# A change to a kernel

A Trainium2 kernel in Tile. Each change is traced through the code before it is run; then its result is given, and at the end why.

## The inputs

From the reference program:

~~~python
D_MODEL = 1024
BATCH = 1
SEQ = 128
DEPTH = 2
DEC_BATCH = 1
DEC_SEQ = 512
PAST_LEN = 128
GRID_W = 64
POS_BASE = 10000.0
EPS = 1e-6
N_MOD = 9
D_FF = 2816
N_HEADS_A = 16
HEAD_DIM_A = 64
D_INNER_A = N_HEADS_A * HEAD_DIM_A
N_GROUPS_A = 2
D_STATE = 128
CONV_A = 5
SSD_CHUNK = 128
D_XBC = D_INNER_A + 2 * N_GROUPS_A * D_STATE
POOL_WINDOWS = (2, 4, 8, 16)
N_POOL_GROUPS = len(POOL_WINDOWS)
POOL_GROUP_DIM = 128
D_POOL = N_POOL_GROUPS * POOL_GROUP_DIM
D_IN_EVEN = D_INNER_A + D_XBC + 2 * N_HEADS_A + D_POOL
D_OUT_EVEN = D_INNER_A + D_POOL
N_HEADS_C = 8
MLP_CHUNK = 128
D_C = 1024
HEAD_DIM_C = D_C // N_HEADS_C
D_D = 1024
CONV_D = 31
D_IN_ODD = 2 * D_C + 2 * D_D
D_OUT_ODD = D_C + D_D
N_EVEN = (DEPTH + 1) // 2
N_ODD = DEPTH // 2
kernel_name = 'hybrid_ssd_pool_gmlp_conformer_diffusion_step'
_first_inputs = setup_inputs
_narrow_inputs = setup_inputs
~~~

The reference program's inputs, by name, type and shape:

~~~text
x_prompt: float32 [1, 128, 1024]
x_sample: float32 [1, 512, 1024]
c: float32 [1, 1024]
state_ssd: float32 [1, 1, 2, 16, 64, 128]
c_ctx: float32 [1024]
w_mod: float32 [2, 1024, 9216]
b_mod: float32 [2, 9216]
norm_g: float32 [2, 3, 1024]
ffn_w_gate: float32 [2, 2, 1024, 2816]
ffn_w_up: float32 [2, 2, 1024, 2816]
ffn_w_down: float32 [2, 2, 2816, 1024]
ev_w_in: float32 [1, 1024, 3104]
ev_conv_w: float32 [1, 5, 1536]
ev_conv_b: float32 [1, 1536]
ev_dt_bias: float32 [1, 2, 16]
ev_a_log: float32 [1, 2, 16]
ev_d_skip: float32 [1, 16]
ev_ssd_norm_g: float32 [1, 1024]
ev_pool_w: float32 [1, 4, 128, 128]
ev_pool_scale: float32 [1, 512]
ev_w_out: float32 [1, 1536, 1024]
od_w_in: float32 [1, 1024, 4096]
od_v_ln_g: float32 [1, 1024]
od_v_ln_b: float32 [1, 1024]
od_sp_w: float32 [1, 8, 128, 128]
od_sp_b: float32 [1, 8, 128]
od_dw_w: float32 [1, 31, 1024]
od_dw_b: float32 [1, 1024]
od_cn_g: float32 [1, 1024]
od_cn_b: float32 [1, 1024]
od_w_out: float32 [1, 2048, 1024]
final_norm_g: float32 [1024]
~~~

## The kernel

This version passes the check below. Parts that the changes do not touch are left out, as marked.

~~~python
from contextlib import ExitStack
import numpy as np
import concourse.bass as bass
import concourse.bacc as bacc
import concourse.tile as tile
from concourse import mybir
from concourse.bass_utils import run_bass_kernel_spmd
F32 = mybir.dt.float32
F32R = mybir.dt.float32r
AF = mybir.ActivationFunctionType
ALU = mybir.AluOpType
PSUM = bass.MemoryType.PSUM
P = 128
D = 1024
KC = 8
T = 640
TH = 320
NP_TOK = 128
NCH = 5
DFF = 2816
NJ = 22
DEPTH = 2
# ... lines 23 to 28 stand in the diff
CONV_A = 5
CONV_D = 31
A, B = 0, 1
SL = (slice(0, TH), slice(TH, T))
SEGS = (((0, 128, 1), (128, 320, 0)), ((320, 640, 0),))
CV = {}
_o = 0
for _n, _w in (("b_mod", 2 * 72), ("norm_g", 2 * 3 * 8), ("final_g", 8), ("ev_cw", 5 * 12), ("ev_cb", 12),
               ("ssd_g", 8), ("pool_s", 4), ("dskip", 8), ("dw_w", 31 * 8), ("dw_b", 8), ("cn_g", 8),
               ("cn_b", 8), ("vln_g", 8), ("vln_b", 8)):
    CV[_n] = _o
    _o += _w
NCV = _o
def build(tc, ap):
    nc = tc.nc
# ... lines 44 to 56 stand in the diff
            return f"{p}_{uid[0]}"
# ... lines 58 to 70 stand in the diff
            return pspool.tile([P, cols], F32, tag="ps", name=nm("ps"))
        cv = cpool.tile([P, NCV], F32, name="cv")
        cst = cpool.tile([P, 3, P], F32, name="cst")
        ident, tri_le, tri_ge = cst[:, 0, :], cst[:, 1, :], cst[:, 2, :]
# ... lines 75 to 77 left out
        mod = cpool.tile([P, DEPTH, NMOD, KC, 2], F32, name="mod")
# ... lines 79 to 81 left out
        def cvc(name, i):
            o = CV[name] + i
            return cv[:, o:o + 1]
# ... lines 85 to 89 left out
        for L in range(DEPTH):
# ... lines 91 to 118 left out
                    add_unit(("ood", m), ap["woo"][m, :, 8 * P:16 * P], 8, 128)
            ffn_units(1)
        loaded = {}
        wpos = [0]
# ... lines 123 to 132 stand in the diff
        def prefetch(i):
            while wpos[0] < len(plan) and wpos[0] <= i:
                load_unit(plan[wpos[0]])
                wpos[0] += 1
        index = {k: i for i, k in enumerate(plan)}
        def W(key):
            prefetch(index[key] + LOOK)
            return loaded[key]
        mst = {}
        def open_mod():
            mst["ctx"] = ExitStack()
            mst["pool"] = mst["ctx"].enter_context(tc.tile_pool(name=nm("modw"), bufs=1, side="right",
                                                                reuse_waits="tile"))
            mst["crow"] = [mst["pool"].tile([P, D], F32, tag=f"crow{i}", name=nm("crow")) for i in range(2)]
            for i, t in enumerate(mst["crow"]):
                nc.scalar.dma_start(out=t, in_=ap["cc"][i].partition_broadcast(P))
# ... lines 149 to 158 stand in the diff
        items = mod_items()
        done = set()
        def mod_item(L, idx, c):
            w = mst["pool"].tile([P, D], F32, tag="wm", name=nm("wm"), bufs=2)
            nc.sync.dma_start(out=w, in_=ap["wm"][L, idx * KC + c])
            for cond in range(2):
                junk = mst["pool"].tile([P, D], mybir.dt.bfloat16, tag="junk", name=nm("junk"), bufs=1)
                V.tensor_tensor_reduce(out=junk, in0=w, in1=mst["crow"][cond], scale=1.0,
# ... lines 167 to 170 left out
                V.tensor_scalar(out=m, in0=m, scalar1=1.0, scalar2=cvc("norm_g", (L * 3 + idx // 3) * 8 + c),
                                op0=ALU.add, op1=ALU.mult)
# ... lines 173 to 184 left out
        def mcol(L, idx, c, cond):
            return mod[:, L, idx, c, cond:cond + 1]
        x = [slab() for _ in range(KC)]
        acc = [None, None]
        def stats(H, src):
            sq = tmp()
            S.activation(out=sq, in_=src, func=AF.Square)
            if acc[H] is None:
                acc[H] = sq
            else:
                V.tensor_add(acc[H], acc[H], sq)
        def finish(H):
            ps = psum()
            TE.matmul(ps[:, :TH], lhsT=ones_d, rhs=acc[H], start=True, stop=True)
            rs = tmp()
            S.activation(out=rs, in_=ps[:, :TH], func=AF.Sqrt, bias=eps_t)
            V.reciprocal(rs, rs)
            acc[H] = None
            return rs
# ... lines 204 to 220 stand in the diff
            TE.matmul(ps, lhsT=wl, rhs=xh, start=False, stop=stop)
        def run_units(H, keys, hnh, hnl, kouter=False, mid=None):
            pss = []
            ws = []
            for key in keys:
                ws.append(W(key))
                pss.append(psum())
            def one(i, k):
                wh, wl = ws[i]
                m = units[keys[i]][2]
                mm3(pss[i][:m, :TH], wh[:, k, :], wl[:, k, :], hnh[k][:, SL[H]], hnl[k][:, SL[H]], k == 0, k == 7)
            if kouter:
                for k in range(8):
                    for i in range(len(keys)):
                        one(i, k)
                    if mid and k in mid:
                        mid[k]()
            else:
                for i in range(len(keys)):
                    for k in range(8):
                        one(i, k)
            return pss
# ... lines 243 to 247 left out
        def out_task(H, m, key, sh, sl, L, gidx, last):
            wh, wl = W(key)
            n = len(sh)
            ps = psum()
            for k in range(n):
                mm3(ps[:, :TH], wh[:, k, :], wl[:, k, :], sh[k][:, SL[H]], sl[k][:, SL[H]], k == 0, k == n - 1)
            x_update(H, m, ps, L, gidx)
            if last:
                stats(H, x[m][:, SL[H]])
        def out_phase(keys, sh, sl, L, gidx, last, nxt=None, lag=3):
# ... lines 258 to 263 left out
            for i in range(8 + lag):
                if i < 8:
                    seq.append((A, i))
                if i >= lag:
                    seq.append((B, i - lag))
            ra = None
            for (H, m) in seq:
# ... lines 271 to 279 stand in the diff
            hnh = [None] * KC
# ... lines 281 to 296 stand in the diff
            hh, hl = {}, {}
            def post(H, j, pg, pu):
                if j not in hh:
                    hh[j] = slab(F32R, "p")
                    hl[j] = slab(F32R, "p")
                sg = tmp()
# ... lines 303 to 317 stand in the diff
                        pg, pu = run_units(H, keys[j], hnh, hnl)
                        post(H, j, pg, pu)
                    pump(3 if (L, f) == (0, 0) else 2)
                if gi < len(GROUPS) - 1:
                    need_mod(L, ig)
                    out_phase([("d", L, f, gi, m) for m in range(8)], [hh[j] for j in range(j0, j1)],
                              [hl[j] for j in range(j0, j1)], L, ig, False)
            def last(nxt):
                j0, j1 = GROUPS[-1]
                out_phase([("d", L, f, len(GROUPS) - 1, m) for m in range(8)], [hh[j] for j in range(j0, j1)],
                          [hl[j] for j in range(j0, j1)], L, ig, True, nxt)
            return last
        def c5(t):
            return t.rearrange("p (c t) -> p c t", t=P)
        def psum5():
            return ((psum(), 0, 3), (psum(), 3, 5))
        def ps5_at(ps, c, rows=slice(0, P)):
            t, c0, _ = ps[0] if c < 3 else ps[1]
            return t[rows, (c - c0) * P:(c - c0 + 1) * P]
        def even(prev):
            first = [("ei", "dt"), ("ei", 0), ("ei", 1), ("ei", 2)]
# ... lines 339 to 345 stand in the diff
            def pad_tile(n, zeros):
                t = ph.tile([P, n], F32, tag="s", name=nm("pad"))
                for a, b in zeros:
                    G.memset(t[:, a:b], 0.0)
                return t
            def fill(H, ps, pad, p0, s0):
                o = SL[H].start
                for (a, b, cond) in SEGS[H]:
# ... lines 354 to 356 left out
            bc = {}
            xs = {}
            z = {}
            def conv_post(H, u, ps):
                if H == A:
                    pads[u] = pad_tile(646, ((0, 2), (130, 132), (644, 646)))
                fill(H, ps, pads[u], 2, 132)
                if H == A:
                    return
                pad = pads.pop(u)
                ci = u + 8 if u < 4 else u - 4
                ac = ph.tile([P, 642], F32, tag="s", name=nm("cacc"))
                V.tensor_scalar(out=ac, in0=pad[:, 0:642], scalar1=cvc("ev_cw", ci), scalar2=cvc("ev_cb", ci),
                                op0=ALU.mult, op1=ALU.add)
                for i in range(1, CONV_A):
                    V.scalar_tensor_tensor(out=ac, in0=pad[:, i:i + 642], scalar=cvc("ev_cw", i * 12 + ci), in1=ac,
                                           op0=ALU.mult, op1=ALU.add)
                o = slab(F32, "p")
                S.activation(out=o[:, 0:128], in_=ac[:, 0:128], func=AF.Silu)
                S.activation(out=o[:, 128:640], in_=ac[:, 130:642], func=AF.Silu)
                if u < 4:
                    bc[u] = o
                else:
                    xs[u - 4] = o
            pooled = {}
            yph, ypl = {}, {}
            def pool_post(H, u, ps):
# ... lines 384 to 391 left out
                lo, hi = 0, 664
                sh = 1
                for step in range(g + 1):
                    nx = ph.tile([P, 664], F32, tag="s", name=nm("pl"))
                    if step == 0:
                        V.tensor_add(nx[:, 1:664], pad[:, 0:663], pad[:, 1:664])
                        lo, hi = 1, 664
                    else:
                        V.tensor_add(nx[:, lo + sh:hi - sh], cur[:, lo:hi - 2 * sh], cur[:, lo + 2 * sh:hi])
                        lo, hi = lo + sh, hi - sh
# ... lines 402 to 409 left out
            def pool_mm(g):
                yph[g] = slab(F32R)
                ypl[g] = slab(F32R)
                for H in (A, B):
                    ps = psum()
                    TE.matmul(ps[:, :TH], lhsT=poolw[:, g, :], rhs=pooled[g][:, SL[H]], start=True, stop=True)
                    t = tmp()
                    S.activation(out=t, in_=ps[:, :TH], func=AF.Copy, scale=cvc("pool_s", g))
                    split(t, yph[g][:, SL[H]], ypl[g][:, SL[H]])
            poolw = big("poolw", [P, 4, P])
            nc.scalar.dma_start(out=poolw, in_=ap["poolw"].rearrange("p (g d) -> p g d", d=P))
            hrow = big("hrow", [P, 2, 32])
            nc.scalar.dma_start(out=hrow, in_=ap["hrow"][0].partition_broadcast(P))
            sel0 = big("sel0", [64, 32])
            nc.scalar.dma_start(out=sel0, in_=ap["sel"])
            sel = big("sel", [64, 32], F32R)
            V.tensor_copy(sel, sel0)
# ... lines 427 to 433 stand in the diff
            wst = big("wst", [P, NCH, 32])
            rows = big("rows", [64, T], F32R)
            def dt_post(H, ps):
                S.copy(dtr[:, SL[H]], ps[:32, :TH])
            def dt_chain():
                ps = psum()
                pv = ps[:, :160].rearrange("p (c h) -> p c h", h=32)
# ... lines 441 to 447 stand in the diff
                V.scalar_tensor_tensor(out=e, in0=v, scalar=-1.0, in1=v, op0=ALU.mult, op1=ALU.max)
                S.activation(out=e, in_=e, func=AF.Exp, scale=-1.0)
                V.tensor_scalar(out=s, in0=e, scalar1=2.0, scalar2=None, op0=ALU.add)
                V.reciprocal(s, s)
                V.tensor_mul(s, s, e)
                V.tensor_mul(s2, s, s)
                V.tensor_scalar(out=q, in0=s2, scalar1=1.0 / 17.0, scalar2=None, op0=ALU.mult)
                for kk in range(7, 0, -1):
                    V.scalar_tensor_tensor(out=q, in0=q, scalar=1.0 / (2 * kk + 1), in1=s2, op0=ALU.add, op1=ALU.mult)
                V.scalar_tensor_tensor(out=q, in0=q, scalar=1.0, in1=s, op0=ALU.add, op1=ALU.mult)
                V.tensor_scalar(out=v, in0=v, scalar1=0.0, scalar2=None, op0=ALU.max)
# ... lines 459 to 465 stand in the diff
                G.memset(ab, 0.0)
                V.tensor_copy(af[:, :, 0:16], a[:, :, 0:16])
                V.tensor_copy(ab[:, :, 16:32], a[:, :, 16:32])
                pc = psum()
                pv = pc[:, :160].rearrange("p (c h) -> p c h", h=32)
                TE.matmul(pc[:, :160], lhsT=tri_le, rhs=af.rearrange("p c h -> p (c h)"), start=True, stop=False)
                TE.matmul(pc[:, :160], lhsT=tri_ge, rhs=ab.rearrange("p c h -> p (c h)"), start=False, stop=True)
                pt = psum()
# ... lines 474 to 485 left out
                for t, c0, c1 in pr:
                    n = (c1 - c0) * P
                    S.copy(rows[0:32, c0 * P:c1 * P], t[0:32, :n])
                    V.tensor_sub(rows[32:64, c0 * P:c1 * P], t[0:32, :n], rows[0:32, c0 * P:c1 * P])
            btok = {}
            sle, sge = {}, {}
            def b_chain(g):
# ... lines 493 to 499 stand in the diff
                ps = psum5()
# ... lines 501 to 507 stand in the diff
                        V.tensor_mul(c5(dst)[:, c0:c1, :], c5(t[:, :n * P]),
                                     tri[:, None, :].to_broadcast([P, n, P]))
            dt_post(A, pa[0])
            for i in range(3):
                conv_post(A, i, pa[1 + i])
            pb = run_units(B, first, hnh, hnl, kouter=True)
# ... lines 514 to 557 stand in the diff
                        TE.matmul(p[:, i * P:(i + 1) * P], lhsT=btok[g][:, c * P:(c + 1) * P],
                                  rhs=xw[:, c * P:(c + 1) * P], start=True, stop=True)
                    pst.append(p)
                fin = ph.tile([P, 2, P], F32, tag="fin", name=nm("fin"), bufs=1)
                for d in range(2):
                    S.copy(fin[:, d, :], pst[d][:, 0:P])
                nc.sync.dma_start(out=ap["ns"][:, :, j * P:(j + 1) * P].rearrange("d n q -> n d q"), in_=fin)
                for i in range(3):
                    for e in range(2):
# ... lines 567 to 637 stand in the diff
                out_phase([("eoa", m) for m in range(8)], yah, yal, 0, 5, True, nxt)
            return last
        def odd(prev):
            first = [("oga", 0), ("ogg", 0), ("oga", 1), ("ogg", 1)]
            hnh, hnl, pa = boundary(first, 1, 4, 3, prev)
# ... lines 643 to 645 left out
            ph = state["pool"]
            def big(name, shape, dt=F32):
                return ph.tile(shape, dt, tag=name, name=nm(name), bufs=1)
# ... lines 649 to 698 left out
            pb = run_units(B, first, hnh, hnl, kouter=True)
# ... lines 700 to 713 left out
            for q in range(2):
                pv = [psum() for _ in range(NCH)]
                for kp in range(4):
                    wh, wl = W(("ov", q, kp))
# ... lines 718 to 750 left out
            for j in range(8):
                us = []
                for H in (A, B):
                    pu, = run_units(H, [("ou", j)], hnh, hnl)
# ... lines 755 to 775 left out
            for H in (A, B):
# ... lines 777 to 785 left out
                rs = finish(H)
                for j in range(8):
                    t = tmp()
                    V.scalar_tensor_tensor(out=t, in0=co[j][:, SL[H]], scalar=cvc("cn_g", j), in1=rs,
                                           op0=ALU.mult, op1=ALU.mult)
                    S.activation(out=t, in_=t, func=AF.Silu, bias=cvc("cn_b", j))
                    split(t, ydh[j][:, SL[H]], ydl[j][:, SL[H]])
# ... lines 793 to 817 stand in the diff
        pv = odd(pv)
        pv = ffn(1, 1, pv)
        def final(H, rs):
            for c in range(KC):
                t = tmp()
                V.scalar_tensor_tensor(out=t, in0=x[c][:, SL[H]], scalar=cvc("final_g", c), in1=rs,
                                       op0=ALU.mult, op1=ALU.mult)
# ... lines 825 to 831 left out
def constants():
# ... lines 833 to 836 left out
    cst = np.concatenate([eye, le, ge], axis=1)
    sel = np.concatenate([np.eye(32, dtype=f), np.eye(32, dtype=f)], axis=0)
# ... lines 839 to 843 left out
    colp = np.concatenate([np.sin(ac), np.cos(ac)], axis=1).astype(f)
    posr = np.ascontiguousarray(rowp.T.reshape(4, P, 8).transpose(1, 0, 2).reshape(P, 32))
    posc = np.ascontiguousarray(colp.T.reshape(4, P, GRID_W).transpose(1, 0, 2).reshape(P, 4 * GRID_W))
    pinv = np.zeros((4, T), f)
    for gi, win in enumerate(POOL_WINDOWS):
        for o, n in ((0, NP_TOK), (NP_TOK, T - NP_TOK)):
            t = np.arange(n)
# ... lines 851 to 857 stand in the diff
    r = {}
    xt = np.concatenate([i["x_prompt"][0], i["x_sample"][0]], axis=0).T
    r["xT"] = c(xt.reshape(KC, P, T).transpose(1, 0, 2))
    for k, n in (("wg", "ffn_w_gate"), ("wu", "ffn_w_up")):
        r[k] = c(i[n].reshape(DEPTH, 2, KC, P, NJ, P).transpose(0, 1, 4, 3, 2, 5).reshape(DEPTH, 2, NJ, P, D))
    r["wd"] = c(i["ffn_w_down"].reshape(DEPTH, 2, NJ, P, KC, P).transpose(0, 1, 4, 3, 2, 5)
                .reshape(DEPTH, 2, KC, P, NJ * P))
# ... lines 865 to 869 left out
    r["wei"] = blocks(np.concatenate([bb, bx, zz, bp], axis=1))
    r["wdt"] = c(bd.reshape(KC, P, 32).transpose(1, 0, 2).reshape(P, 256))
    r["weo"] = blocks(i["ev_w_out"][0])
    w = i["od_w_in"][0]
    r["woi"] = blocks(np.concatenate([w[:, 0:1024], w[:, 2048:4096]], axis=1))
# ... lines 875 to 880 stand in the diff
        chunk_cols(i["ev_conv_w"][0]), chunk_cols(i["ev_conv_b"][0]), chunk_cols(i["ev_ssd_norm_g"][0]),
        chunk_cols(i["ev_pool_scale"][0]), chunk_cols(np.repeat(i["ev_d_skip"][0], 64)),
        chunk_cols(i["od_dw_w"][0]), chunk_cols(i["od_dw_b"][0]), chunk_cols(i["od_cn_g"][0]),
        chunk_cols(i["od_cn_b"][0]), chunk_cols(i["od_v_ln_g"][0]), chunk_cols(i["od_v_ln_b"][0])], axis=1))
    r["hrow"] = c(np.stack([i["ev_dt_bias"][0].reshape(32), i["ev_a_log"][0].reshape(32)], axis=0)[None])
    r["poolw"] = c(i["ev_pool_w"][0].transpose(1, 0, 2).reshape(P, 512))
    r["spw"] = c(i["od_sp_w"][0].transpose(2, 0, 1).reshape(P, 1024))
# ... lines 888 to 904 left out
~~~

## The check

Each version is built for the chip and then run in the instruction-level simulator with its race detector on. The run must end, and the outputs must be finite and agree with the reference within bounds. A version can fail by a data race, a semaphore race, a deadlock, NaN or inf, wrong values, a read of memory that it has not written, or a refusal by the build. The simulator fills memory that was never written with NaN and refuses most reads of bytes that still belong to an earlier tile. Tile gives a tile its slot at its first write; tiles of one tag take their slots in the order in which the code first writes them, while other ready work may be reordered; a deadlock over slots is found when the kernel is built.

## Change 1, to the kernel above

~~~diff
--- before.py
+++ after.py
@@ -23,6 +23,9 @@
 NMOD = 9
 NH = 16
 EPS = 1e-6
+WB = 11
+RB = 3
+PE_TAPS = 4
 GRID_W = 64
 GROUPS = ((0, 8), (8, 15), (15, 22))
 POOL_WINDOWS = (2, 4, 8, 16)
@@ -44,13 +47,13 @@
     V, S, TE, G = nc.vector, nc.scalar, nc.tensor, nc.gpsimd
     ctx = ExitStack()
     with ctx:
-        ctx.enter_context(tc.manual_schedule(engines={mybir.EngineType.PE, mybir.EngineType.SP}))
+        ctx.enter_context(tc.manual_schedule(engines={mybir.EngineType.PE}))
         cpool = ctx.enter_context(tc.tile_pool(name="consts", bufs=1))
         wpool = ctx.enter_context(tc.tile_pool(name="weights", bufs=1))
         spool = ctx.enter_context(tc.tile_pool(name="slabs", bufs=24))
         tpool = ctx.enter_context(tc.tile_pool(name="temps", bufs=8))
         pspool = ctx.enter_context(tc.tile_pool(name="psum", bufs=8, space=PSUM))
-        state = {"pool": None, "ctx": None}
+        state = {"pool": None, "ctx": None, "raw": None}
         uid = [0]
         def nm(p):
             uid[0] += 1
@@ -58,13 +61,15 @@
         def slab(dt=F32, where="s", cols=T):
             pool = spool if where == "s" else state["pool"]
             return pool.tile([P, cols], dt, tag="s", name=nm("slab"))
-        def open_phase(bufs):
+        def open_phase(bufs, raw=False):
             state["ctx"] = ExitStack()
             state["pool"] = state["ctx"].enter_context(tc.tile_pool(name=nm("phase"), bufs=bufs, reuse_waits="tile"))
+            state["raw"] = state["pool"] if raw else None
         def close_phase():
             if state["ctx"] is not None:
                 state["ctx"].close()
                 state["ctx"] = None
+                state["raw"] = None
         def tmp(cols=TH, dt=F32):
             return tpool.tile([P, cols], dt, tag="t", name=nm("tmp"))
         def psum(cols=512):
@@ -123,10 +128,11 @@
         LOOK = 2
         def load_unit(key):
             src, n, m = units[key]
-            raw = wpool.tile([P, n, m], F32, tag="w", name=nm("wr"), bufs=12)
+            rp, rtag, rb = (wpool, "w", WB) if state["raw"] is None else (state["raw"], "raw", RB)
+            raw = rp.tile([P, n, m], F32, tag=rtag, name=nm("wr"), bufs=rb)
             nc.sync.dma_start(out=raw, in_=src.rearrange("p (n m) -> p n m", m=m))
-            hi = wpool.tile([P, n, m], F32R, tag="w", name=nm("wh"), bufs=12)
-            lo = wpool.tile([P, n, m], F32R, tag="w", name=nm("wl"), bufs=12)
+            hi = wpool.tile([P, n, m], F32R, tag="w", name=nm("wh"), bufs=WB)
+            lo = wpool.tile([P, n, m], F32R, tag="w", name=nm("wl"), bufs=WB)
             S.copy(hi, raw)
             V.tensor_sub(lo, raw, hi)
             loaded[key] = (hi, lo)
@@ -149,10 +155,11 @@
                 S.activation(out=t, in_=t, func=AF.Silu)
         def close_mod():
             mst["ctx"].close()
-        open_mod()
         def mod_items():
             for L in range(DEPTH):
                 for idxs in ((0, 1), (2,), (3, 4), (5,), (6, 7), (8,)):
+                    if L == 0 and idxs == (0, 1):
+                        continue
                     for c in range(KC):
                         for idx in idxs:
                             yield L, idx, c
@@ -204,17 +211,16 @@
         def split(src, hi, lo):
             S.copy(hi, src)
             V.tensor_sub(lo, src, hi)
-        def apply_mod(H, rs, L, isc, ish, hnh, hnl):
-            for c in range(KC):
-                t = tmp()
-                o = SL[H].start
-                for (a, b, cond) in SEGS[H]:
-                    V.scalar_tensor_tensor(out=t[:, a - o:b - o], in0=x[c][:, a:b], scalar=mcol(L, isc, c, cond),
-                                           in1=rs[:, a - o:b - o], op0=ALU.mult, op1=ALU.mult)
-                    S.activation(out=hnh[c][:, a:b], in_=t[:, a - o:b - o], func=AF.Identity,
-                                 bias=mcol(L, ish, c, cond))
-                    V.scalar_tensor_tensor(out=hnl[c][:, a:b], in0=t[:, a - o:b - o], scalar=mcol(L, ish, c, cond),
-                                           in1=hnh[c][:, a:b], op0=ALU.add, op1=ALU.subtract)
+        def apply_mod(H, c, rs, L, isc, ish, hnh, hnl):
+            t = tmp()
+            o = SL[H].start
+            for (a, b, cond) in SEGS[H]:
+                V.scalar_tensor_tensor(out=t[:, a - o:b - o], in0=x[c][:, a:b], scalar=mcol(L, isc, c, cond),
+                                       in1=rs[:, a - o:b - o], op0=ALU.mult, op1=ALU.mult)
+                S.activation(out=hnh[c][:, a:b], in_=t[:, a - o:b - o], func=AF.Identity,
+                             bias=mcol(L, ish, c, cond))
+                V.scalar_tensor_tensor(out=hnl[c][:, a:b], in0=t[:, a - o:b - o], scalar=mcol(L, ish, c, cond),
+                                       in1=hnh[c][:, a:b], op0=ALU.add, op1=ALU.subtract)
         def mm3(ps, wh, wl, xh, xl, start, stop):
             TE.matmul(ps, lhsT=wh, rhs=xh, start=start, stop=False)
             TE.matmul(ps, lhsT=wh, rhs=xl, start=False, stop=False)
@@ -271,9 +277,8 @@
                 out_task(H, m, keys[m], sh, sl, L, gidx, True)
                 if H == B and m == 8 - lag:
                     ra = finish(A)
-                    if nxt:
-                        nxt(A, ra)
-            return ra
+            if nxt:
+                nxt(A, ra)
         def boundary(first_keys, L, isc, ish, prev):
             need_mod(L, isc)
             need_mod(L, ish)
@@ -281,16 +286,90 @@
             hnl = [None] * KC
             def nxt(H, rs):
                 if H == A:
+                    prefetch(index[first_keys[-1]])
                     for c in range(KC):
                         hnh[c] = slab(F32R)
                         hnl[c] = slab(F32R)
-                apply_mod(H, rs, L, isc, ish, hnh, hnl)
+                for c in range(KC):
+                    apply_mod(H, c, rs, L, isc, ish, hnh, hnl)
             prev(nxt)
             def mid():
                 nxt(B, finish(B))
             pa = run_units(A, first_keys, hnh, hnl, kouter=True, mid={1: mid})
             close_phase()
             return hnh, hnl, pa
+        def startup(keys):
+            sctx = ExitStack()
+            sp = sctx.enter_context(tc.tile_pool(name="startup", bufs=1, side="right"))
+            ccol = sp.tile([P, 2 * KC], F32, name="ccol")
+            nc.scalar.dma_start(out=ccol, in_=ap["ccol"])
+            posr = sp.tile([P, 4, 8], F32, name="posr")
+            posc = sp.tile([P, 4, 64], F32, name="posc")
+            nc.scalar.dma_start(out=posr, in_=ap["posr"].rearrange("p (c r) -> p c r", r=8))
+            nc.scalar.dma_start(out=posc, in_=ap["posc"].rearrange("p (c r) -> p c r", r=64))
+            nc.scalar.dma_start(out=cv, in_=ap["cvec"])
+            nc.scalar.dma_start(out=cst, in_=ap["cst"].rearrange("p (i t) -> p i t", t=P))
+            msel = sp.tile([P, 2], F32, name="msel")
+            nc.scalar.dma_start(out=msel, in_=ap["msel"])
+            for c in range(KC):
+                nc.sync.dma_start(out=x[c], in_=ap["xT"][:, c, :])
+            wms = []
+            for b in range(4):
+                w = sp.tile([P, KC, 512], F32, name=f"wm0_{b}")
+                nc.sync.dma_start(out=w, in_=ap["wm0"][b].rearrange("p (k m) -> p k m", m=512))
+                wms.append(w)
+                if b == 0:
+                    prefetch(len(keys) - 1)
+            scol = sp.tile([P, KC, 32], F32, name="scol")
+            G.memset(scol, 0.0)
+            S.activation(out=scol[:, :, 0:2], in_=ccol.rearrange("p (k c) -> p k c", c=2), func=AF.Silu)
+            for c in range(KC):
+                v = x[c][:, P:].rearrange("p (r w) -> p r w", w=GRID_W)
+                if c < 4:
+                    V.tensor_add(v, v, posr[:, c, :, None].to_broadcast([P, 8, GRID_W]))
+                else:
+                    V.tensor_add(v, v, posc[:, c - 4:c - 3, :].to_broadcast([P, 8, GRID_W]))
+                for H in (A, B):
+                    stats(H, x[c][:, SL[H]])
+            def block(b):
+                ps = psum()
+                for kk in range(2):
+                    for g in range(4):
+                        k = 4 * kk + g
+                        TE.matmul(ps[32 * g:32 * g + 32, :], lhsT=scol[:, k, :], rhs=wms[b][:, k, :],
+                                  start=(kk == 0), stop=(kk == 1))
+                r = sp.tile([P, 512], F32, tag="r", name=nm("r"), bufs=2)
+                S.copy(r, ps)
+                pt = psum()
+                for q in range(4):
+                    TE.matmul(pt[:, 2 * q:2 * q + 2], lhsT=r[:, q * P:(q + 1) * P], rhs=msel, start=True, stop=True)
+                for q in range(2):
+                    c = 2 * b + q
+                    V.tensor_scalar(out=mod[:, 0, 0, c, :], in0=pt[:, 2 * q:2 * q + 2], scalar1=cvc("b_mod", c),
+                                    scalar2=None, op0=ALU.add)
+                    m = mod[:, 0, 1, c, :]
+                    V.tensor_scalar(out=m, in0=pt[:, 4 + 2 * q:6 + 2 * q], scalar1=cvc("b_mod", KC + c), scalar2=1.0,
+                                    op0=ALU.add, op1=ALU.add)
+                    V.tensor_scalar(out=m, in0=m, scalar1=cvc("norm_g", c), scalar2=None, op0=ALU.mult)
+            rs = {}
+            rs[A] = finish(A)
+            rs[B] = finish(B)
+            hnh = [slab(F32R) for _ in range(KC)]
+            hnl = [slab(F32R) for _ in range(KC)]
+            ws = [W(k) for k in keys]
+            pss = {H: [psum() for _ in keys] for H in (A, B)}
+            for b in range(4):
+                block(b)
+                for c in (2 * b, 2 * b + 1):
+                    for H in (A, B):
+                        apply_mod(H, c, rs[H], 0, 1, 0, hnh, hnl)
+                for c in (2 * b, 2 * b + 1):
+                    for H in (A, B):
+                        for (wh, wl), ps in zip(ws, pss[H]):
+                            mm3(ps[:, :TH], wh[:, c, :], wl[:, c, :], hnh[c][:, SL[H]], hnl[c][:, SL[H]],
+                                c == 0, c == 7)
+            sctx.close()
+            return hnh, hnl, pss
         def ffn(L, f, prev):
             isc, ish, ig = (1, 0, 2) if f == 0 else (7, 6, 8)
             keys = [[("g", L, f, j), ("u", L, f, j)] for j in range(NJ)]
@@ -303,15 +382,25 @@
                 S.activation(out=sg, in_=pg[:, :TH], func=AF.Silu)
                 V.tensor_mul(sg, sg, pu[:, :TH])
                 split(sg, hh[j][:, SL[H]], hl[j][:, SL[H]])
-            hnh, hnl, pa = boundary(keys[0] + keys[1], L, isc, ish, prev)
-            open_phase(16)
-            if (L, f) == (0, 1):
+            if prev is None:
+                hnh, hnl, pss = startup(keys[0] + keys[1][:1])
+                open_phase(16, raw=True)
                 open_mod()
-            post(A, 0, pa[0], pa[1])
-            post(A, 1, pa[2], pa[3])
-            pb = run_units(B, keys[0] + keys[1], hnh, hnl, kouter=True)
-            post(B, 0, pb[0], pb[1])
-            post(B, 1, pb[2], pb[3])
+                for H in (A, B):
+                    post(H, 0, pss[H][0], pss[H][1])
+                for H in (A, B):
+                    pu, = run_units(H, keys[1][1:], hnh, hnl)
+                    post(H, 1, pss[H][2], pu)
+            else:
+                hnh, hnl, pa = boundary(keys[0] + keys[1], L, isc, ish, prev)
+                open_phase(16, raw=True)
+                if (L, f) == (0, 1):
+                    open_mod()
+                post(A, 0, pa[0], pa[1])
+                post(A, 1, pa[2], pa[3])
+                pb = run_units(B, keys[0] + keys[1], hnh, hnl, kouter=True)
+                post(B, 0, pb[0], pb[1])
+                post(B, 1, pb[2], pb[3])
             for gi, (j0, j1) in enumerate(GROUPS):
                 for j in range(max(j0, 2), j1):
                     for H in (A, B):
@@ -339,7 +428,7 @@
             hnh, hnl, pa = boundary(first, 0, 4, 3, prev)
             need_mod(0, 8)
             close_mod()
-            open_phase(25)
+            open_phase(29)
             ph = state["pool"]
             def big(name, shape, dt=F32):
                 return ph.tile(shape, dt, tag=name, name=nm(name), bufs=1)
@@ -427,7 +516,7 @@
             aneg = big("aneg", [P, 32])
             S.activation(out=aneg, in_=hrow[:, 1, :], func=AF.Exp)
             V.tensor_scalar(out=aneg, in0=aneg, scalar1=-1.0, scalar2=None, op0=ALU.mult)
-            dtr = big("dtr", [32, T])
+            dtr = ph.tile([32, T], F32, tag="s", name="dtr")
             dt = big("dt", [P, NCH, 32])
             nfb = big("nfb", [P, NCH, 32])
             dec = big("dec", [P, NCH, 32])
@@ -441,7 +530,7 @@
                 for c in range(NCH):
                     TE.matmul(pv[:, c, :], lhsT=dtr[:, c * P:(c + 1) * P], rhs=ident[:32, :32], start=True, stop=True)
                 def small():
-                    return ph.tile([P, NCH, 32], F32, tag="sm", name=nm("sm"), bufs=6)
+                    return tmp(NCH * 32).rearrange("p (c h) -> p c h", h=32)
                 v, e, s, s2, q = small(), small(), small(), small(), small()
                 bias = hrow[:, 0:1, :].to_broadcast([P, NCH, 32])
                 V.tensor_add(v, pv, bias)
@@ -459,7 +548,7 @@
                 V.scalar_tensor_tensor(out=dt, in0=q, scalar=2.0, in1=v, op0=ALU.mult, op1=ALU.add)
             def cum_chain():
                 def small():
-                    return ph.tile([P, NCH, 32], F32, tag="sm", name=nm("sm"), bufs=6)
+                    return tmp(NCH * 32).rearrange("p (c h) -> p c h", h=32)
                 a, af, ab = small(), small(), small()
                 V.tensor_mul(a, dt, aneg[:, None, :].to_broadcast([P, NCH, 32]))
                 G.memset(af, 0.0)
@@ -493,7 +582,7 @@
                 ps = psum5()
                 for c in range(NCH):
                     TE.matmul(ps5_at(ps, c), lhsT=bc[g][:, c * P:(c + 1) * P], rhs=ident, start=True, stop=True)
-                btok[g] = slab()
+                btok[g] = slab(F32, "p")
                 for t, c0, c1 in ps:
                     S.copy(btok[g][:, c0 * P:c1 * P], t[:, :(c1 - c0) * P])
             def score_chain(g):
@@ -501,7 +590,7 @@
                 for c in range(NCH):
                     TE.matmul(ps5_at(ps, c), lhsT=bc[g][:, c * P:(c + 1) * P], rhs=bc[2 + g][:, c * P:(c + 1) * P],
                               start=True, stop=True)
-                sle[g], sge[g] = slab(), slab()
+                sle[g], sge[g] = slab(F32, "p"), slab(F32, "p")
                 for t, c0, c1 in ps:
                     n = c1 - c0
                     for dst, tri in ((sle[g], tri_le), (sge[g], tri_ge)):
@@ -514,44 +603,50 @@
             dt_post(B, pb[0])
             for i in range(3):
                 conv_post(B, i, pb[1 + i])
-            side = {3: dt_chain, 5: cum_chain}
-            for u in range(3, 24):
+            eop = [("eop", m) for m in range(8)]
+            side = {3: dt_chain, 5: cum_chain, 7: lambda: b_chain(0), 9: lambda: score_chain(0)}
+            for u in range(3, 12):
                 for H in (A, B):
                     ps, = run_units(H, [("ei", u)], hnh, hnl)
-                    if u < 12:
-                        conv_post(H, u, ps)
-                    elif u >= 20:
-                        pool_post(H, u, ps)
-                    else:
-                        if H == A:
-                            z[u - 12] = slab(F32, "p")
-                        S.activation(out=z[u - 12][:, SL[H]], in_=ps[:, :TH], func=AF.Silu)
+                    conv_post(H, u, ps)
                 if u in side:
                     side[u]()
-            for g in range(4):
-                pool_mm(g)
-            b_chain(0)
-            score_chain(0)
-            eop = [("eop", m) for m in range(8)]
-            eop_tasks = [(H, m) for m in range(8) for H in (A, B)]
-            def pair(j):
+            def z_task(H, j):
+                def f():
+                    ps, = run_units(H, [("ei", 12 + j)], hnh, hnl)
+                    if H == A:
+                        z[j] = slab(F32, "p")
+                    S.activation(out=z[j][:, SL[H]], in_=ps[:, :TH], func=AF.Silu)
+                return f
+            def pool_task(H, g):
+                def f():
+                    ps, = run_units(H, [("ei", 20 + g)], hnh, hnl)
+                    pool_post(H, 20 + g, ps)
+                return f
+            fillers = [z_task(H, j) for j in range(8) for H in (A, B)]
+            fillers += [pool_task(H, g) for g in range(4) for H in (A, B)]
+            def fill_one():
+                if fillers:
+                    fillers.pop(0)()
+            xt, hf, hb, yps = {}, {}, {}, {}
+            def tr_part(j):
+                hf[j], hb[j] = slab(F32, "p"), slab(F32, "p")
+                nc.sync.dma_start(out=hf[j][:, P:2 * P], in_=ap["st"][0, :, j * P:(j + 1) * P])
+                nc.sync.dma_start(out=hb[j][:, 4 * P:5 * P], in_=ap["st"][1, :, j * P:(j + 1) * P])
+                ps = psum5()
+                for c in range(NCH):
+                    TE.matmul(ps5_at(ps, c), lhsT=xs[j][:, c * P:(c + 1) * P], rhs=ident, start=True, stop=True)
+                xt[j] = slab(F32, "p")
+                for t, c0, c1 in ps:
+                    S.copy(xt[j][:, c0 * P:c1 * P], t[:, :(c1 - c0) * P])
+            def st_part(j):
                 g = j // 4
-                hs = slice(2 * j, 2 * j + 2)
-                hf, hb = slab(), slab()
-                nc.sync.dma_start(out=hf[:, P:2 * P], in_=ap["st"][0, :, j * P:(j + 1) * P])
-                nc.sync.dma_start(out=hb[:, 4 * P:5 * P], in_=ap["st"][1, :, j * P:(j + 1) * P])
-                ps = psum5()
-                for c in range(NCH):
-                    TE.matmul(ps5_at(ps, c), lhsT=xs[j][:, c * P:(c + 1) * P], rhs=ident, start=True, stop=True)
-                xt = slab()
-                for t, c0, c1 in ps:
-                    S.copy(xt[:, c0 * P:c1 * P], t[:, :(c1 - c0) * P])
                 pst = []
                 for d, cs in ((0, (0, 1, 2, 3)), (1, (0, 2, 3, 4))):
-                    xw = slab()
+                    xw = slab(F32, "p")
                     w = wst[:, :, 16 * d + 2 * j:16 * d + 2 * j + 2]
                     V.tensor_mul(xw.rearrange("p (c h q) -> p c h q", c=NCH, h=2),
-                                 xt.rearrange("p (c h q) -> p c h q", c=NCH, h=2),
+                                 xt[j].rearrange("p (c h q) -> p c h q", c=NCH, h=2),
                                  w[:, :, :, None].to_broadcast([P, NCH, 2, 64]))
                     p = psum()
                     for i, c in enumerate(cs):
@@ -567,71 +662,98 @@
                         q = slice(e * 64, e * 64 + 64)
                         h = 2 * j + e
                         c = 1 + i
-                        V.scalar_tensor_tensor(out=c5(hf)[:, c + 1, q], in0=c5(hf)[:, c, q], scalar=dec[:, c, h:h + 1],
-                                               in1=c5(pst[0])[:, c, q], op0=ALU.mult, op1=ALU.add)
+                        V.scalar_tensor_tensor(out=c5(hf[j])[:, c + 1, q], in0=c5(hf[j])[:, c, q],
+                                               scalar=dec[:, c, h:h + 1], in1=c5(pst[0])[:, c, q],
+                                               op0=ALU.mult, op1=ALU.add)
                         c = 4 - i
-                        V.scalar_tensor_tensor(out=c5(hb)[:, c - 1, q], in0=c5(hb)[:, c, q],
+                        V.scalar_tensor_tensor(out=c5(hb[j])[:, c - 1, q], in0=c5(hb[j])[:, c, q],
                                                scalar=dec[:, c, 16 + h:17 + h], in1=c5(pst[1])[:, c - 1, q],
                                                op0=ALU.mult, op1=ALU.add)
-                yps = psum5()
-                for e in range(2):
-                    h = 2 * j + e
-                    q = slice(e * 64, e * 64 + 64)
-                    pf, pbk = psum5(), psum5()
-                    for pp, hh in ((pf, h), (pbk, 16 + h)):
-                        for t, c0, c1 in pp:
-                            TE.matmul(t[:, :(c1 - c0) * P], lhsT=sel[:, hh:hh + 1].to_broadcast([64, P]),
-                                      rhs=rows[:, c0 * P:c1 * P], start=True, stop=True)
-                    E = slab(F32, "p")
-                    for c in range(NCH):
-                        S.activation(out=c5(E)[:, c, :], in_=ps5_at(pf, c), func=AF.Identity, bias=nfb[:, c, h:h + 1])
-                    ctf, ctb = slab(F32, "p"), slab(F32, "p")
-                    for ct, pp in ((ctf, pf), (ctb, pbk)):
-                        S.activation(out=ct[:, P:3 * P], in_=pp[0][0][:, P:3 * P], func=AF.Exp)
-                        S.activation(out=ct[:, 3 * P:], in_=pp[1][0][:, :2 * P], func=AF.Exp)
-                        V.tensor_mul(ct[:, P:], ct[:, P:], bc[2 + g][:, P:])
-                    for c in range(NCH):
-                        V.scalar_tensor_tensor(out=c5(E)[:, c, :], in0=ps5_at(pbk, c), scalar=nfb[:, c, 16 + h:17 + h],
-                                               in1=c5(E)[:, c, :], op0=ALU.add, op1=ALU.min)
-                    S.activation(out=E, in_=E, func=AF.Exp)
-                    Gm = slab(F32, "p")
-                    for c in range(NCH):
-                        S.activation(out=c5(Gm)[:, c, :], in_=c5(sge[g])[:, c, :], func=AF.Copy,
-                                     scale=dt[:, c, 16 + h:17 + h])
-                    for c in range(NCH):
-                        V.scalar_tensor_tensor(out=c5(Gm)[:, c, :], in0=c5(sle[g])[:, c, :], scalar=dt[:, c, h:h + 1],
-                                               in1=c5(Gm)[:, c, :], op0=ALU.mult, op1=ALU.add)
-                    V.tensor_mul(Gm, Gm, E)
-                    for c in range(NCH):
-                        o = ps5_at(yps, c, q)
-                        TE.matmul(o, lhsT=c5(xt)[:, c, q], rhs=c5(Gm)[:, c, :], start=True, stop=(c == 0))
-                        if c > 0:
-                            TE.matmul(o, lhsT=c5(hf)[:, c, q], rhs=c5(ctf)[:, c, :], start=False, stop=False)
-                            TE.matmul(o, lhsT=c5(hb)[:, c, q], rhs=c5(ctb)[:, c, :], start=False, stop=True)
-                for t, c0, c1 in yps:
+            heads = {}
+            def head_part(h):
+                g = h // 8
+                pf, pbk = psum5(), psum5()
+                for pp, hh in ((pf, h), (pbk, 16 + h)):
+                    for t, c0, c1 in pp:
+                        TE.matmul(t[:, :(c1 - c0) * P], lhsT=sel[:, hh:hh + 1].to_broadcast([64, P]),
+                                  rhs=rows[:, c0 * P:c1 * P], start=True, stop=True)
+                E = slab(F32, "p")
+                for c in range(NCH):
+                    S.activation(out=c5(E)[:, c, :], in_=ps5_at(pf, c), func=AF.Identity, bias=nfb[:, c, h:h + 1])
+                ctf, ctb = slab(F32, "p"), slab(F32, "p")
+                for ct, pp in ((ctf, pf), (ctb, pbk)):
+                    S.activation(out=ct[:, P:3 * P], in_=pp[0][0][:, P:3 * P], func=AF.Exp)
+                    S.activation(out=ct[:, 3 * P:], in_=pp[1][0][:, :2 * P], func=AF.Exp)
+                for c in range(NCH):
+                    V.scalar_tensor_tensor(out=c5(E)[:, c, :], in0=ps5_at(pbk, c), scalar=nfb[:, c, 16 + h:17 + h],
+                                           in1=c5(E)[:, c, :], op0=ALU.add, op1=ALU.min)
+                S.activation(out=E, in_=E, func=AF.Exp)
+                for ct in (ctf, ctb):
+                    V.tensor_mul(ct[:, P:], ct[:, P:], bc[2 + g][:, P:])
+                Gm = slab(F32, "p")
+                for c in range(NCH):
+                    S.activation(out=c5(Gm)[:, c, :], in_=c5(sge[g])[:, c, :], func=AF.Copy,
+                                 scale=dt[:, c, 16 + h:17 + h])
+                for c in range(NCH):
+                    V.scalar_tensor_tensor(out=c5(Gm)[:, c, :], in0=c5(sle[g])[:, c, :], scalar=dt[:, c, h:h + 1],
+                                           in1=c5(Gm)[:, c, :], op0=ALU.mult, op1=ALU.add)
+                V.tensor_mul(Gm, Gm, E)
+                heads[h] = (Gm, ctf, ctb)
+            def y_part(j):
+                yp = psum5()
+                for c in range(NCH):
+                    for w in range(3 if c > 0 else 1):
+                        for e in range(2):
+                            q = slice(e * 64, e * 64 + 64)
+                            Gm, ctf, ctb = heads[2 * j + e]
+                            l, r = ((xt[j], Gm), (hf[j], ctf), (hb[j], ctb))[w]
+                            TE.matmul(ps5_at(yp, c, q), lhsT=c5(l)[:, c, q], rhs=c5(r)[:, c, :],
+                                      start=(w == 0), stop=(w == 2 or c == 0))
+                for t, c0, c1 in yp:
                     sl = slice(c0 * P, c1 * P)
                     V.scalar_tensor_tensor(out=xs[j][:, sl], in0=xs[j][:, sl], scalar=cvc("dskip", j),
                                            in1=t[:, :(c1 - c0) * P], op0=ALU.mult, op1=ALU.add)
                     V.tensor_mul(z[j][:, sl], z[j][:, sl], xs[j][:, sl])
                 for H in (A, B):
                     stats(H, z[j][:, SL[H]])
+            tr_part(0)
+            fill_one()
+            st_part(0)
+            head_part(0)
+            fill_one()
             for j in range(8):
-                if j == 4:
+                head_part(2 * j + 1)
+                fill_one()
+                if j < 7:
+                    tr_part(j + 1)
+                if j == 3:
                     b_chain(1)
-                    score_chain(1)
-                pair(j)
-                for _ in range(4 if j < 4 else 0):
-                    H, m = eop_tasks.pop(0)
-                    out_task(H, m, eop[m], [yph[g] for g in range(4)], [ypl[g] for g in range(4)], 0, 5, False)
+                fill_one()
+                if j < 7:
+                    st_part(j + 1)
+                    if j == 3:
+                        score_chain(1)
+                    head_part(2 * j + 2)
+                y_part(j)
+            while len(fillers) > 2:
+                fill_one()
+            rs_y = [finish(A), finish(B)]
+            for g in range(3):
+                pool_mm(g)
+            while fillers:
+                fill_one()
+            pool_mm(3)
+            eop_tasks = [(H, m) for m in range(8) for H in (A, B)]
+            for H, m in eop_tasks:
+                out_task(H, m, eop[m], [yph[g] for g in range(4)], [ypl[g] for g in range(4)], 0, 5, False)
             yah, yal = [], []
             for j in range(8):
-                yah.append(slab(F32R))
-                yal.append(slab(F32R))
+                yah.append(slab(F32R, "p"))
+                yal.append(slab(F32R, "p"))
             for H in (A, B):
-                rs = finish(H)
                 for j in range(8):
                     t = tmp()
-                    V.scalar_tensor_tensor(out=t, in0=z[j][:, SL[H]], scalar=cvc("ssd_g", j), in1=rs,
+                    V.scalar_tensor_tensor(out=t, in0=z[j][:, SL[H]], scalar=cvc("ssd_g", j), in1=rs_y[H],
                                            op0=ALU.mult, op1=ALU.mult)
                     split(t, yah[j][:, SL[H]], yal[j][:, SL[H]])
             def last(nxt):
@@ -793,25 +915,7 @@
             def last(nxt):
                 out_phase([("ood", m) for m in range(8)], ydh, ydl, 1, 5, True, nxt)
             return last
-        nc.scalar.dma_start(out=cv, in_=ap["cvec"])
-        nc.scalar.dma_start(out=cst, in_=ap["cst"].rearrange("p (i t) -> p i t", t=P))
-        posr = tpool.tile([P, 4, 8], F32, tag="t", name="posr")
-        posc = tpool.tile([P, 4, 64], F32, tag="t", name="posc")
-        nc.scalar.dma_start(out=posr, in_=ap["posr"].rearrange("p (c r) -> p c r", r=8))
-        nc.scalar.dma_start(out=posc, in_=ap["posc"].rearrange("p (c r) -> p c r", r=64))
-        for c in range(KC):
-            nc.scalar.dma_start(out=x[c], in_=ap["xT"][:, c, :])
-        def start(nxt):
-            for c in range(KC):
-                v = x[c][:, P:].rearrange("p (r w) -> p r w", w=GRID_W)
-                if c < 4:
-                    V.tensor_add(v, v, posr[:, c, :, None].to_broadcast([P, 8, GRID_W]))
-                else:
-                    V.tensor_add(v, v, posc[:, c - 4:c - 3, :].to_broadcast([P, 8, GRID_W]))
-                for H in (A, B):
-                    stats(H, x[c][:, SL[H]])
-            nxt(A, finish(A))
-        pv = ffn(0, 0, start)
+        pv = ffn(0, 0, None)
         pv = even(pv)
         pv = ffn(0, 1, pv)
         pv = ffn(1, 0, pv)
@@ -851,7 +955,11 @@
             lo = np.clip(t - win // 2, 0, n)
             hi = np.clip(t - win // 2 + win, 0, n)
             pinv[gi, o:o + n] = f(1.0) / (hi - lo).astype(f)
-    return dict(cst=cst, sel=sel, posr=posr, posc=posc, pinv=pinv)
+    msel = np.zeros((P, 2), f)
+    for g in range(4):
+        msel[32 * g, 0] = 1.0
+        msel[32 * g + 1, 1] = 1.0
+    return dict(cst=cst, sel=sel, msel=msel, posr=posr, posc=posc, pinv=pinv)
 def layout(i):
     i = {k: np.asarray(v) for k, v in i.items()}
     c = np.ascontiguousarray
@@ -875,6 +983,8 @@
     r["wov"] = c(w[:, 1024:2048].reshape(4, 2, P, 2, 512).transpose(3, 0, 2, 1, 4).reshape(2, 4, P, 1024))
     r["woo"] = blocks(i["od_w_out"][0])
     r["wm"] = c(i["w_mod"].transpose(0, 2, 1).reshape(DEPTH, 72, P, D))
+    r["wm0"] = c(i["w_mod"][0, :, 0:2048].reshape(KC, P, 2, 4, 256).transpose(3, 1, 0, 2, 4).reshape(4, P, KC * 512))
+    r["ccol"] = c(np.stack([i["c"][0], i["c_ctx"]], axis=1).reshape(KC, P, 2).transpose(1, 0, 2).reshape(P, 2 * KC))
     r["cc"] = c(np.stack([i["c"][0], i["c_ctx"]], axis=0))
     r["cvec"] = c(np.concatenate([
         chunk_cols(i["b_mod"]), chunk_cols(i["norm_g"]), chunk_cols(i["final_norm_g"]),
~~~

### Trace

1. Hunks in order.
- Constants `WB = 11`, `RB = 3`, `PE_TAPS = 4`.
- `manual_schedule` keeps only PE; `state["raw"]` is added.
- `open_phase(bufs, raw)` and `close_phase` set and clear `state["raw"]`.
- `load_unit`: raw goes to tag "w" or to the phase tag "raw" (3 slots); "w" drops from 12 to 11 slots.
- The early `open_mod()` goes; `mod_items` skips L 0, idx (0, 1).
- `apply_mod` works on one chunk `c`.
- `out_phase` calls `nxt(A, ra)` after its loop.
- `boundary.nxt` prefetches the first keys.
- New `startup`: right-side pool with `wm0_b`, `scol`, `msel`, `r`; PSUM tag "ps".
- `ffn`: a `prev is None` branch; `open_phase(16, raw=True)`.
- `even`: phase 25 to 29 slots; `dtr`, `btok`, `sle`, `sge` move to phase tag "s"; `small()` moves to tag "t".
- `pair` splits into `tr_part`, `st_part`, `head_part`, `y_part`, with fillers; `rs_y`; `yah`, `yal` move to the phase.
- The old start block goes.
- Host: `msel`, `wm0`, `ccol`.

2. Startup PSUM slots (8). The two `finish` tiles are released after their Sqrt. `pss` holds 2 × 3 = 6 tiles from c = 0 until `post`. Each `block` needs `ps` and `pt`: 6 + 2 = 8. For b = 1, `ps` waits on block 0's `ps`, freed by `S.copy(r, ps)`; `pt` waits on the V reads of block 0. Neither depends on later PE work. It fits exactly.

3. `block` accumulation. Do four open groups share one bank? Each writes `ps[32 * g:32 * g + 32, :]` with M = 32, one quadrant apiece. The Trainium skill, PSUM — Partial Sum Buffer, states that `first_mm` clears the bank only on the quadrants written and that groups in different quadrants are independent. All use K = 128, so these are column tiles of one row tile. `pt` has four start-and-stop matmuls on columns 0:2, 2:4, 4:6, 6:8; nothing accumulates. `S.copy(r, ps)` reads 128 × 512, all written, with `scol` zeroed by `G.memset`.

4. Startup values. `wm0` reshapes to (k, p, s, b, 256) and transposes to (b, p, k, s, 256): columns 0:256 are idx 0, chunks 2b and 2b+1; 256:512 are idx 1. `pt[:, 2q:2q+2]` is idx 0, `pt[:, 4+2q:6+2q]` is idx 1. `msel` sums partitions 32g + cond over g, which covers k = 0..7. Bias columns c and KC + c agree with 72 = 9 × 8; `norm_g` index c matches `(L * 3 + idx // 3) * 8 + c` at zero. `apply_mod(..., 0, 1, 0, ...)` gives isc 1, ish 0. `cv` and `cst` are loaded in `startup` before any `cvc` read. `wm0` takes 4 × 16 KiB while the phase pool is closed.

5. `y_part` accumulation. e = 0 writes partitions 0:64, e = 1 writes 64:128: different quadrants. Per c the order is w = 0, 1, 2, so chunk c closes before chunk c + 1's start clears the bits. `hf` is defined for chunks 1 (DMA) and 2, 3, 4; `hb` for 4 (DMA) and 3, 2, 1; `ctf[:, P:]` is written. Only c > 0 reads them. The sums stand.

6. Filler order. 16 + 8 = 24 fillers; 2 pop before the loop, 2 per trip. `y_part(j)` runs after 2 + 2(j+1) pops and needs 2j + 2. At j = 7, 18 are popped, including pool g = 0. The drain leaves g = 3's pair, so `pool_mm(0..2)` has its inputs. `b_chain(1)` precedes `st_part(4)`; `score_chain(1)` precedes `head_part(8)`. `head_part(7)` still uses g = 0. The order of `plan` is left out.

7. Phase tag "s", 29 slots, at trip j = 0. Live before: `xs` 8, `bc[1..3]` 3 (`bc[0]` ends at `score_chain(0)`), `btok[0]`, `sle[0]`, `sge[0]` 3: 14. Add `hf`, `hb`, `xt` of 0: 17; `z[0]`: 18; head 0 keeps `Gm`, `ctf`, `ctb`: 21; head 1: 24; `z[1]`: 25; `tr_part(1)`: 28; `xw` 29, and the second `xw` waits for the first's matmuls, which precede its own on PE. Both are then freed: 28.

8. `head_part(2)`, still before `y_part(0)`. `E` takes slot 29. `ctf` is first written by `S.activation(out=ct[:, P:3 * P], in_=pp[0][0]...)` and needs a 30th. Which tile can free? Heads 0 and 1, `xt[0]`, `hf[0]`, `hb[0]`, `xs[0]` free only in `y_part(0)`. `E` frees at `V.tensor_mul(Gm, Gm, E)`, which needs `Gm`, first written after `ctf` and `ctb`. So the head waits for `y_part(0)`. Its matmuls follow head 2's four matmuls on PE, and those need only PSUM slots. The question moves to PSUM.

9. PSUM at that point. `pf` and `pbk` hold 4 tiles until the `ct` activations. `pst` of `st_part(1)` is freed by V work and `S.copy(fin...)` that need no slot of phase tag "s". `yp` needs 2: 6 of 8. `y_part(0)`'s matmuls can run and free 9 slabs, provided ACT and DVE work is reordered, which holds since only PE is manual. Its V lines need no new "s" tile; `stats` uses tag "t". No cycle at j = 0. Trip 1's first four matmuls need 4 more banks: two are free, and head 2 can now drain.

10. Middle trips. At `head_part(2j+2)` the count is: `xs` 8 − j, `z` j + 2, so 10; two heads 6; two tr sets 6; bc and score tiles. For j = 1, 2: 10 + 12 + 6 = 28 as above (`btok[0]` drops after `st_part(3)`). At j = 3: after `head_part(7)`, `bc[2]`, `sle[0]`, `sge[0]` free; `btok[1]` is added, `bc[1]` frees after the score matmuls: 22 + `bc[3]`, `btok[1]`, `sle[1]`, `sge[1]` = 26. At j = 7 only 8 `z` exist, and pool pads enter against fewer live tiles. Does `tr_part(j+1)` always fit without `y_part(j)`? It peaks at 28, `xw` at 29, within the limit with one slot to cycle.

11. Tag "t", 8 slots. `dt_chain` holds 5, `cum_chain` 3. `acc[A]`, `acc[B]` live from `y_part(0)` to `finish`; `rs_y` then holds 2 through `pool_mm` and the eop tasks, where `last` is False and `stats` is skipped. Six remain to cycle. `x_update` and part of `pool_post` are left out.

12. Tag "w", 11 slots. In `boundary`, four units need 8 hi/lo tiles; `W` of the last key prefetches 2 further: 12 tiles. During an ffn phase raw sits elsewhere; the twelfth tile waits until a first unit is released, after `run_units(B, ...)`. Those readers need only the 8 tiles written earlier, so PE proceeds. With raw in "w" (leaving `even`): raw 5 is the 9th, hi and lo 10th and 11th, raw frees, raw 6 takes it, hi 6 waits likewise. Raw tiles of a phase pool are traced before `close_phase`.

13. Space. `even` adds 4 × 664 × 4 = 10,624 B and drops `dtr` 2,560, "sm" 3,840, and one "w" slot 4,096: net about 128 B. ffn adds 12,288 − 4,096 beside the mod pool; the total cannot be formed from the printed lines.

14. Weighing. No certain fault appears. The riskiest point is `ctf`'s first write in `head_part(2j+2)` with "s" full; it is closed by `manual_schedule(engines={mybir.EngineType.PE})`, which lets `y_part(j)` run and release slabs. A slot deadlock is the next likeliest outcome, then space. The forecast is a pass.

Verdict before the run: it passes the check (chance of passing: 57 in 100).

### Result

The version passed the check.

## Why change 1 passed

A near version deadlocked:

~~~text
DeadlockException: Deadlock detected!
Tile slab_993_6740 (needed by I-6741, InstTensorTensor from kernel.py::648) is waiting for a slot of tag 's' of pool 'phase_759' (bufs=29); all of that tag's slots are held by slab_780_5287, slab_782_5297, slab_790_5369, slab_827_5648, slab_835_5720, slab_838_5730, slab_846_5802, slab_854_5874, slab_857_5884, slab_858_5885, slab_866_5959, slab_874_6031, slab_884_6079, slab_911_6248, slab_947_6467, slab_948_6469, slab_949_6470, slab_952_6480, slab_964_6553, slab_965_6554, slab_966_6567, slab_976_6631, slab_977_6632, slab_978_6645, slab_981_6664, slab_986_6698, slab_987_6700, slab_988_6701, slab [cut]
[cut]
~~~

From that version to this one:

~~~diff
--- before.py
+++ after.py
@@ -724,14 +724,14 @@
             for j in range(8):
                 head_part(2 * j + 1)
-                if j == 2:
-                    b_chain(1)
-                if j == 3:
-                    score_chain(1)
                 fill_one()
                 if j < 7:
                     tr_part(j + 1)
+                if j == 3:
+                    b_chain(1)
                 fill_one()
                 if j < 7:
                     st_part(j + 1)
+                    if j == 3:
+                        score_chain(1)
                     head_part(2 * j + 2)
                 y_part(j)
~~~

The tightest place is the first `xw = slab(F32, "p")` of `st_part(j + 1)`. PE keeps code order under `manual_schedule`. The `st_part` matmuls read `xw` and stand before those of `y_part(j)`, which free the heads, `xt`, `hf` and `hb`. So `xw` must find one of the 29 "s" slots without `y_part(j)`. The rule comes from the code; the message gives `bufs=29`.

For j = 0, 1, 2 the live tiles are `xs` and `z` 10, two heads 6, two `tr_part` sets 6, `bc[1..3]`, `btok[0]`, `sle[0]`, `sge[0]` 6. That is 28, and `xw` takes the 29th. `if j == 3: b_chain(1)` keeps this margin. By then `btok[0]` is released, and `bc[2]`, `sle[0]`, `sge[0]` end with `head_part(7)`. At j = 3, `xw` meets 22 + `bc[1]`, `bc[3]`, `btok[1]` = 25.

The near version calls `b_chain(1)` at `j == 2`. `btok[1]` joins `btok[0]`, and `bc[1]` stays live for `score_chain(1)`: 28 + 1 = 29. The numbers that `nm` gives place the tiles. After head 5's `ctf`, `ctb`, `Gm` (976 to 978), `b_chain(1)` names two PSUM tiles and then `btok[1]`, `slab_981_6664`. After `hf[3]` and `hb[3]` (987, 988) come two PSUM tiles, `xt[3]` (991) and the filler's PSUM tile, so `slab_993_6740` is the first `xw` of `st_part(3)`, and the waiting InstTensorTensor I-6741 is the `V.tensor_mul` into it. That deadlock is found while building, so no program results. The simulator pass settles nothing about the chip.

The trace in hindsight. Step 14 names a wrong cause: "closed by `manual_schedule(engines={mybir.EngineType.PE})`". Step 9 likewise says "provided ACT and DVE work is reordered". The `y_part(j)` matmuls need no "s" slot, only earlier-coded ACT and DVE work and 6 of 8 banks, so they free 9 slabs without reordering (not run).

Steps 7 and 10 decided it: 28 live tiles, `xw` 29th.

Step 10 says "For j = 1, 2: 10 + 12 + 6 = 28" at `head_part(2j+2)`. At `head_part(6)` the count is 27, since `btok[0]` is gone.

Steps 6 and 12 rested on the left-out `plan`, step 11 on `x_update` and `pool_post`, and step 13 left the ffn total open. The pass settles these for the check.

To carry over. When a change software-pipelines stages over one pool tag with PE held in code order, count the live tiles on every trip at each first write whose matmul readers precede the releasing matmuls. A long-lived tile allocated one trip earlier can use up a one-slot margin.
